# A change to a kernel

A Trainium2 kernel in raw Bass. Each change is traced through the code before it is run; then its result is given, and at the end why.

## The inputs

From the reference program:

~~~python
D_MODEL = 1024
BATCH = 1
SEQ = 256
DEPTH = 2
DEC_BATCH = 8
DEC_SEQ = 8
PAST_LEN = 2048
PAGE_SIZE = 128
D_RNN = D_MODEL
N_RNN_HEADS = 16
RNN_BLOCK = D_RNN // N_RNN_HEADS
RG_CONV_W = 4
RG_C = 8.0
D_CONV = D_MODEL
CC_CONV_W = 31
D_FF = 2816
N_EXPERTS = 8
TOP_K = 2
D_FF_EXPERT = 1408
N_DENSE = (DEPTH + 1) // 2
N_MOE = DEPTH // 2
D_IN = 2 * D_RNN + 2 * D_CONV + 2 * D_MODEL
EPS = 1e-6
kernel_name = "hybrid_rglru_conformer_adaln_moe_step"
_drawn_inputs = setup_inputs
def setup_inputs(seed: int = 0) -> dict:
    key = jax.random.key(seed)
    ks = iter(jax.random.split(key, 48))
    nrm = lambda shape, s: jax.random.normal(next(ks), shape, jnp.float32) * s
    D = D_MODEL
    u = jax.random.uniform(next(ks), (DEPTH, D_RNN), jnp.float32, 0.9, 0.999)
    a0 = u ** (1.0 / RG_C)
    rg_lambda = jnp.log(a0) - jnp.log1p(-a0)
    return {
        "x_prompt": nrm((BATCH, SEQ, D), 1.0),
        "x_sample": nrm((DEC_BATCH, DEC_SEQ, D), 1.0),
        "c_prompt": nrm((BATCH, D), 1.0),
        "c_sample": nrm((DEC_BATCH, D), 1.0),
        "state_rglru_h": nrm((DEPTH, DEC_BATCH, D_RNN), 0.5),
        "state_rglru_conv": nrm((DEPTH, DEC_BATCH, RG_CONV_W - 1, D_RNN), 1.0),
        "state_cconv": nrm((DEPTH, DEC_BATCH, CC_CONV_W - 1, D_CONV), 0.5),
        "ada_w": nrm((DEPTH, D, 6 * D), 0.5 * D ** -0.5),
        "ada_b": nrm((DEPTH, 6 * D), 0.02),
        "norm1_g": 1.0 + nrm((DEPTH, D), 0.02),
        "norm2_g": 1.0 + nrm((DEPTH, D), 0.02),
        "w_in": nrm((DEPTH, D, D_IN), D ** -0.5),
        "rg_conv_w": nrm((DEPTH, RG_CONV_W, D_RNN), RG_CONV_W ** -0.5),
        "rg_conv_b": nrm((DEPTH, D_RNN), 0.02),
        "rg_wa": nrm((DEPTH, N_RNN_HEADS, RNN_BLOCK, RNN_BLOCK), RNN_BLOCK ** -0.5),
        "rg_ba": nrm((DEPTH, D_RNN), 0.02),
        "rg_wx": nrm((DEPTH, N_RNN_HEADS, RNN_BLOCK, RNN_BLOCK), RNN_BLOCK ** -0.5),
        "rg_bx": nrm((DEPTH, D_RNN), 0.02),
        "rg_lambda": rg_lambda,
        "w_branch_a": nrm((DEPTH, D_RNN, D), D_RNN ** -0.5),
        "cc_dw_w": nrm((DEPTH, CC_CONV_W, D_CONV), CC_CONV_W ** -0.5),
        "cc_dw_b": nrm((DEPTH, D_CONV), 0.02),
        "cc_ln_g": 1.0 + nrm((DEPTH, D_CONV), 0.02),
        "cc_ln_b": nrm((DEPTH, D_CONV), 0.02),
        "w_branch_b": nrm((DEPTH, D_CONV, D), D_CONV ** -0.5),
        "b_branch_b": nrm((DEPTH, D), 0.02),
        "w_out": nrm((DEPTH, D, D), D ** -0.5),
        "ffn_w_gate": nrm((N_DENSE, D, D_FF), D ** -0.5),
        "ffn_w_up": nrm((N_DENSE, D, D_FF), D ** -0.5),
        "ffn_w_down": nrm((N_DENSE, D_FF, D), D_FF ** -0.5),
        "moe_router_w": nrm((N_MOE, D, N_EXPERTS), D ** -0.5),
        "moe_router_b": nrm((N_MOE, N_EXPERTS), 0.01),
        "moe_w_gate": nrm((N_MOE, N_EXPERTS, D, D_FF_EXPERT), D ** -0.5),
        "moe_w_up": nrm((N_MOE, N_EXPERTS, D, D_FF_EXPERT), D ** -0.5),
        "moe_w_down": nrm((N_MOE, N_EXPERTS, D_FF_EXPERT, D), D_FF_EXPERT ** -0.5),
        "final_norm_g": 1.0 + nrm((D,), 0.02),
    }
def setup_inputs(seed=0):
    import zlib
    import numpy as np
    out = dict(_drawn_inputs(seed))
    spreads = {}
    factors = {'rg_ba': 8.0, 'rg_bx': 3.862, 'final_norm_g': 2.953}
    for name, (base, spread) in spreads.items():
        noise = np.random.default_rng([zlib.crc32(name.encode()), seed]).standard_normal(out[name].shape)
        drawn = base * np.exp(spread * noise) if base else spread * noise
        out[name] = __import__('jax').numpy.asarray(drawn.astype(out[name].dtype))
    for name, factor in factors.items():
        out[name] = (out[name] * factor).astype(out[name].dtype)
    return out
~~~

## The kernel

This version passes the check below. Parts that the changes do not touch are left out, as marked.

~~~python
from contextlib import ExitStack
import concourse.bass as bass
from concourse import mybir
F32 = mybir.dt.float32
F32R = mybir.dt.float32r
BF16 = mybir.dt.bfloat16
I32 = mybir.dt.int32
ALU = mybir.AluOpType
ACT = mybir.ActivationFunctionType
AX = mybir.AxisListType
P = 128
DEPTH = 2
D = 1024
NT = D // P
TP = 256
NB, TS = 8, 8
T = TP + NB * TS
NSEQ = 1 + NB
KR, KC = 4, 31
PR, PC = KR - 1, KC - 1
XR_W = PR + TP + NB * (PR + TS)
U_W = PC + TP + NB * (PC + TS)
NF = 2816 // P
# ... lines 24 to 28 left out
RING = 4
PER_LAYER = 48 + 8 + 8 + 8
DENSE = 3 * NF
C_LAYER = (0, PER_LAYER + DENSE)
NCHUNK = 2 * PER_LAYER + DENSE
NSLICE = 12
MCH = 8 * 352
MRAW, MSPL = 4, 3
MPER = 12
GW, DW = FE // 4, D // 4
NBLK = 12
MDVE = 5 * MCH // 8
TT = (128, 128, 64)
_COL = {}
_n = 0
for _l in range(DEPTH):
    for _name, _w in (("n1g", NT), ("n2g", NT), ("rgw", KR * NT), ("rgb", NT), ("ba", NT), ("bx", NT),
                      ("lam", NT), ("ccw", KC * NT), ("ccb", NT), ("lng", NT), ("lnb", NT), ("bbb", NT),
# ... lines 47 to 60 left out
def build(nc, stream, ada, moe, cols_d, cst_d, wrg_d, x_d, rc_d, cc_d, y_o, h_o, rc_o, cc_o):
    with ExitStack() as ctx:
        def sem(name):
            return ctx.enter_context(nc.semaphore(name))
        at = [16512]
        def place(name, shape, dt, offset=None):
            size = 2 if dt == BF16 else 4
            for n in shape[1:]:
                size *= n
            if offset is None:
                offset = at[0]
                at[0] += (size + 31) // 32 * 32
            return nc.alloc_sbuf_tensor_at(name, shape, dt, offset=offset)
# ... lines 74 to 81 left out
        mod = [place(f"mod{l}", [P, 48, NSEQ], F32) for l in range(DEPTH)]
        modrow = place("modrow", [P, 512], F32)
        std = place("std", [P, T], F32)
        rstd = place("rstd", [P, T], F32)
        mean = place("mean", [P, T], F32)
        hlast = place("hlast", [P, NT, NSEQ], F32)
        rclast = place("rclast", [P, NT, NSEQ, PR], F32)
        nbi = place("nbi", [P, 2], I32)
        ebi = place("ebi", [P, NBLK], I32)
        o_xn = at[0]
# ... lines 92 to 94 left out
        tmp = place("tmp", [P, RING, T], F32)
# ... lines 96 to 100 left out
        o_arena = at[0]
        gy = place("gy", [P, NT, T], F32)
        sga = place("sga", [P, NT, T], F32)
        upad = place("upad", [P, NT, U_W], F32)
        o_xr = at[0]
        xrp = place("xrp", [P, NT, XR_W], F32)
        th = place("th", [P, NT, T], F32, o_xr)
        o_xc = at[0]
        xc = place("xc", [P, NT, T], F32)
        sgb = place("sgb", [P, NT, T], F32, o_xc)
        o_a = at[0]
# ... lines 112 to 114 left out
        bb = place("bb", [P, NT, T], F32)
        q_lo = place("q_lo", [P, NT, T], F32R, o_b)
        o_v = at[0]
        v = place("v", [P, NT, T], F32)
        assert o_v + 18432 <= 229344, o_v
# ... lines 120 to 126 stand in the diff
        mhi = place("mhi", [P, MSPL, MCH], F32R, o_arena)
        mlo = place("mlo", [P, MSPL, MCH], F32R, o_arena + MSPL * MCH * 4)
        assert o_arena + 2 * MSPL * MCH * 4 <= o_b
# ... lines 130 to 149 left out
        ps = [ctx.enter_context(nc.psum_tensor(f"ps{i}", [P, 512], F32)) for i in range(8)]
        def col(name, l, i):
            n = _COL[name, l] if l is not None else _COL[name]
            return cols[:, bass.ds(n + i, 1)]
        def cv(name, l, w):
            n = _COL[name, l] if l is not None else _COL[name]
            return cols[:, n:n + w]
# ... lines 157 to 161 left out
        rc_in = sem("rc_in")
        raw_landed = [sem(f"raw_landed{i}") for i in range(RING)]
        hi_ready = sem("hi_ready")
        lo_ready = sem("lo_ready")
# ... lines 166 to 172 stand in the diff
        mod_copied = sem("mod_copied")
        mod_ready = sem("mod_ready")
        csil_ready = sem("csil_ready")
        pad_ready = sem("pad_ready")
# ... lines 177 to 182 left out
        norm_ready = sem("norm_ready")
        rg_done = sem("rg_done")
        rg_sig = sem("rg_sig")
        rg_exp = sem("rg_exp")
        rg_sq = sem("rg_sq")
# ... lines 188 to 193 stand in the diff
        m_ready = sem("m_ready")
        dve_c = sem("dve_c")
# ... lines 196 to 228 left out
        def seg(buf, i, hist, off):
            w = hist + TS
            p0 = hist + TP
            prompt = buf[:, i, off:off + TP]
            s = buf[:, i, p0:p0 + NB * w].rearrange("p (b t) -> p b t", b=NB)[:, :, off:off + TS]
            return prompt, s
        def samples(ap):
            return ap[:, TP:T].rearrange("p (b t) -> p b t", b=NB)
# ... lines 237 to 240 left out
        def stages(l):
            c = C_LAYER[l]
            return dict(gg=c, xr=c + 16, yr=c + 24, ga=c + 32, ba=c + 40, gb=c + 48, bb=c + 56, wo=c + 64,
                        gu=c + 72, dn=c + 72 + 2 * NF)
# ... lines 245 to 251 stand in the diff
        R_REL, R_M = 560, 560 + 3 * NBLK * NE
        block = ctx.enter_context(nc.Block())
        @block.sync
        def _(e):
# ... lines 256 to 267 stand in the diff
            for c in range(RING):
                chunk(c, c)
            e.dma_start(wrg[:], wrg_d[0]).then_inc(wrg_in, 16)
            def run(c0, n):
                k, r = n // 4, n % 4
                if k:
                    with e.Fori(0, k) as g:
                        for j in range(4):
                            e.wait_ge(lo_ready, g * 4 + (c0 + j - RING + 1))
                            chunk(c0 + j, g * 4 + (c0 + j))
                for j in range(4 * k, n):
                    e.wait_ge(lo_ready, c0 + j - RING + 1)
                    chunk(c0 + j, c0 + j)
            def states(l):
                for i in range(NT):
                    for buf, h, src in ((xrp, PR, rc_d), (upad, PC, cc_d)):
# ... lines 284 to 292 stand in the diff
                e.wait_ge(st_ready, 2 * l + 2)
                e.dma_start(h_o[l], hlast[:]).then_inc(out_done, 16)
                e.wait_ge(tmp_used, T_BASE[l] + 16)
                e.dma_start(cc_o[l, :, :, 0, :], upad[:, :, TP:TP + PC]).then_inc(out_done, 16)
                for i in range(NT):
                    e.dma_start(cc_o[l, :, i, 1:NSEQ, :], upad[:, i, PC + TP:].rearrange(
                        "p (b t) -> p b t", b=NB)[:, :, TS:TS + PC]).then_inc(out_done, 16)
# ... lines 300 to 303 left out
            e.dma_start(adas[1][0][:], ada[NSLICE]).then_inc(ada_landed[0], 16)
# ... lines 305 to 307 left out
            e.wait_ge(norm_ready, 2 * NT)
            e.dma_start(adas[1][1][:], ada[NSLICE + 1]).then_inc(ada_landed[1], 16)
            with e.Fori(0, 5) as g:
                for h in range(2):
                    for j in range(4):
                        c = st0["gu"] + 4 + 4 * h + j
                        e.wait_ge(lo_ready, g * 8 + (c - RING + 1))
                        chunk(c, g * 8 + c)
                    e.wait_ge(ada_rows, g * 2 + (NSLICE + h + 1))
# ... lines 317 to 340 left out
            for i in range(NT):
                e.wait_ge(y_out, i + 1)
                e.dma_start(y_o[:, i, :], bb[:, i, :]).then_inc(out_done, 16)
            e.wait_ge(out_done, DEPTH * STORES + 16 * NT)
        @block.gpsimd
        def _(e):
# ... lines 347 to 349 left out
            def low(c_static, c):
                s = c_static % RING
                e.wait_ge(hi_ready, c + 1)
                e.tensor_tensor(wlo[:, s, :], raw[:, s, :], whi[:, s, :].bitcast(F32), ALU.subtract
                                ).then_inc(lo_ready, 1)
            def run(c0, n):
                k = n // 4
                with e.Fori(0, k) as g:
                    for j in range(4):
                        low(c0 + j, g * 4 + (c0 + j))
                for c in range(c0 + 4 * k, c0 + n):
                    low(c, c)
            def pads():
                e.memset(upad[:, :, 0:PC], 0.0).then_inc(pad_ready, 1)
# ... lines 364 to 376 stand in the diff
                e.tensor_tensor(mlo[:, s % MSPL, MDVE:], mraw[:, s % MRAW, MDVE:],
                                mhi[:, s % MSPL, MDVE:].bitcast(F32), ALU.subtract).then_inc(m_lo_pool, 1)
# ... lines 379 to 393 left out
        def _(e):
            def split_mm(out, w, x2, start, stop):
                e.matmul(out, w[0], x2[0], start=start, stop=False)
                e.matmul(out, w[0], x2[1], start=False, stop=False)
# ... lines 398 to 404 stand in the diff
                    if c_static - E_OFF[l] >= RING:
                        e.wait_ge(evac_done, c - (E_OFF[l] + 3))
                    for k in range(NT):
                        if ready is not None:
                            e.wait_ge(*ready(k))
                        mm = split_mm(ps[s][:, 0:T], wtile(s, k), (xs[0][:, k, :], xs[1][:, k, :]),
                                      k == 0, k == NT - 1)
                    mm.then_inc(chunk_done, 1)
                if ready is not None or n < 4:
                    for c in range(c0, c0 + min(n, 4)):
                        one(c, c, ready if c == c0 else None)
                    c0, n = c0 + 4, n - 4
                if n > 0:
# ... lines 418 to 423 stand in the diff
                for k in range(NT):
                    q = 32 * (k % 4)
                    mm = e.matmul(ps[5][q:q + 32, :], csil[:, k, :], mk[:, k, :], start=k < 4, stop=k >= 4)
                mm.then_inc(ada_rows, 1)
            def turn(s):
                e.wait_ge(row_copied, s + 2)
                e.wait_ge(mod_copied, s + 1)
                for j in range(4):
                    mm = e.matmul(ps[6][:, NSEQ * j:NSEQ * (j + 1)], modrow[:, j * P:(j + 1) * P],
                                  ct("sel", NSEQ), start=True, stop=True)
                mm.then_inc(ada_turned, 1)
            def stat(buf, waits):
# ... lines 436 to 440 left out
            def norm(n):
                stat(ab, {i: (sq_ready, NT * n + i + 1) for i in range(NT)})
            e.sem_inc(ada_turned, 1)
# ... lines 444 to 458 stand in the diff
                        e.wait_ge(conv_step, CONVS * l + 2 * (2 * 2 * KC) + 2 * 2 * KR * (i // 2 + 1))
                    for w in range(2):
# ... lines 461 to 463 left out
                        e.matmul(ps[4 + n % 4][:, 0:T], wrg[:, w, i, :], xc[:, i, :], start=True, stop=True
                                 ).then_inc(rg_done, 1)
                main(l, st["ga"], 8, xs)
# ... lines 467 to 472 stand in the diff
                main(l, st["gb"] + 6, 2, xs)
                main(l, st["bb"], 8, (q_hi, q_lo), lambda k: (v_ready, NT * l + k + 1))
# ... lines 475 to 483 stand in the diff
                            s = cs % RING
                            e.wait_ge(lo_ready, c + 1)
                            e.wait_ge(evac_done, c - 3)
                            for k in range(NT):
                                if first and j == 0:
                                    e.wait_ge(norm_ready, NT + k + 1)
# ... lines 490 to 503 stand in the diff
                        s = cs % RING
                        e.wait_ge(lo_ready, k + (st["dn"] + 1))
                        e.wait_ge(tmp_used, k * 2 + (T_GU + 2))
# ... lines 507 to 519 left out
            e.wait_ge(norm_ready, 3 * NT + 1)
# ... lines 521 to 616 left out
        def _(e):
            links = [0]
            def link(ins):
                links[0] += 1
                ins.then_inc(act_c, 1)
                e.wait_ge(act_c, links[0])
            def high(c_static, c):
                s = c_static % RING
                e.wait_ge(raw_landed[s], (c - c_static) * 4 + 16 * (c_static // RING + 1))
# ... lines 626 to 632 stand in the diff
                        e.wait_ge(tmp_used, c - c0_first + (t0 - RING + 1))
                    evac(c_static - c0_first, c - c0_first, ps[c_static % RING][:, 0:T]).then_inc(evac_done, 1)
                    if splits:
                        high(c_static + RING, c + RING)
                c0_first = c0
                if t0 == 0 or not splits or n < 4:
                    for c in range(c0, c0 + min(n, 4)):
                        one(c, c)
                    c0, n = c0 + 4, n - 4
                if n > 0:
# ... lines 643 to 648 stand in the diff
                e.wait_ge(ada_rows, s + 1)
                e.wait_ge(ada_turned, s + 1)
                e.activation(modrow[:], ps[5][:], ACT.Copy).then_inc(row_copied, 1)
            def mod_copy(l, s):
                e.wait_ge(ada_turned, s + 2)
                e.activation(mod[l][:, bass.ds((s - NSLICE * l) * 4, 4), :].rearrange("p a b -> p (a b)"),
                             ps[6][:, 0:4 * NSEQ], ACT.Copy).then_inc(mod_copied, 1)
            def square(n, i):
                if n == 4:
                    e.wait_ge(x_final, 1)
# ... lines 659 to 670 stand in the diff
                        e.activation(bb[:, i, :], bb[:, i, :], ACT.Copy, scale=col("fg", None, i)
                                     ).then_inc(y_out, 1)
                    return
                for i in range(NT):
                    e.wait_ge(xs_ready, NT * n + i + 1)
                    e.activation(bb[:, i, 0:TP], bb[:, i, 0:TP], ACT.Identity,
                                 scale=mod[l][:, 24 * k + 8 + i, 0:1], bias=mod[l][:, 24 * k + i, 0:1]
                                 ).then_inc(hn_ready, 1)
            e.sem_inc(row_copied, 1)
            e.sem_inc(mod_copied, 1)
            e.wait_ge(x_in, 48)
            e.wait_ge(const_ready, 3)
            e.activation(csil[:, :, 0:NSEQ], cv("c", None, NT * NSEQ).rearrange("p (k b) -> p k b", b=NSEQ),
                         ACT.Silu).then_inc(csil_ready, 1)
            for l in range(DEPTH):
# ... lines 686 to 692 stand in the diff
                high(c, c)
            for l in range(DEPTH):
# ... lines 695 to 703 stand in the diff
                    return e.activation(sa_of(xrp, i, PR), samples(p), ACT.Copy)
                def sa_of(buf, i, hist):
# ... lines 706 to 713 stand in the diff
                        e.wait_ge(rg_done, 2 * NT * l + n + 1)
                        e.activation(buf[:, i, :], ps[4 + n % 4][:, 0:T], ACT.Sigmoid, bias=col(b, l, i)
# ... lines 716 to 718 left out
                for i in range(NT):
                    e.activation(th[:, i, :], ab[:, i, :], ACT.Tanh, scale=sp8[:, l, i:i + 1])
                    ins = e.activation(ab[:, i, :], ab[:, i, :], ACT.Exp, scale=sp8[:, l, i:i + 1])
                ins.then_inc(rg_exp, 1)
# ... lines 723 to 731 left out
                e.activation(mean[:], ps[4][:, 0:T], ACT.Copy, scale=1.0 / D).then_inc(ln_act, 1)
# ... lines 733 to 737 left out
                e.activation(std[:], ps[4][:, 0:T], ACT.Sqrt, bias=eps[:], scale=1.0 / D).then_inc(std_ready, 1)
# ... lines 739 to 747 left out
                for j in range(4):
                    stage(l, st["wo"] + 4 + j, 1, lambda _, i, p: ev_tmp(j, i, p), t0=tb + 28 + j, splits=l == 0)
                    square(2 * l + 1, j)
# ... lines 751 to 773 stand in the diff
                    for c in range(st["dn"] + 20 + 4, st["dn"] + NF + 4):
                        high(c, c)
                    e.wait_ge(chunk_done, st["dn"] + NF)
                    for m in range(NT):
                        e.wait_ge(tmp_used, T_GU + 2 * NF + m - 3)
                        e.activation(tmp[:, m % RING, :], ps[m][:, 0:T], ACT.Copy).then_inc(evac_done, 1)
            def mhigh(b, q):
# ... lines 781 to 784 left out
                e.activation(mhi[:, s % MSPL, :], mraw[:, s % MRAW, :], ACT.Copy).then_inc(m_hi, 1)
# ... lines 786 to 799 left out
            def gathered(n):
                e.wait_ge(g_done, n + 1)
                for h in range(2):
                    ins = e.activation(xg_hi[:, 4 * h:4 * h + 4, :].rearrange("p a s -> p (a s)"), ps[6 + h][:],
# ... lines 804 to 836 left out
        def _(e):
            links = [0]
            def link(ins):
                links[0] += 1
                ins.then_inc(dve_c, 1)
                e.wait_ge(dve_c, links[0])
            def low(n, out, hi, src):
                return e.tensor_tensor(out, src, hi.bitcast(F32), ALU.subtract)
# ... lines 845 to 848 left out
            def norm(n, split):
                l, k = n // 2, n % 2
                e.wait_ge(std_ready, (1, 3, 4, 6, 7)[n])
                link(e.reciprocal(rstd[:], std[:]))
                if n == 4:
                    for i in range(NT):
                        e.tensor_tensor(bb[:, i, :], x[:, i, :], rstd[:], ALU.mult).then_inc(xs_ready, 1)
                    return
# ... lines 857 to 862 stand in the diff
                                     ALU.add))
                if not split:
                    e.sem_inc(norm_ready, 1)
                else:
                    for i in range(NT):
                        e.wait_ge(hn_ready, NT * n + i + 1)
# ... lines 869 to 901 stand in the diff
                link(e.tensor_tensor(samples(src), samples(src), bc_t(mod[l][:, k + i, 1:]), ALU.mult))
                e.tensor_tensor(samples(x[:, i, :]), samples(x[:, i, :]), samples(src), ALU.add
# ... lines 904 to 923 left out
            flat = lambda buf: buf[:].rearrange("p i t -> p (i t)")
# ... lines 925 to 931 stand in the diff
                def make_u(i):
                    e.wait_ge(evac_done, st["gg"] - eo + 2 * i + 2)
                    s = 2 * i % RING
                    pr, sa = seg(upad, i, PC, PC)
                    e.tensor_tensor(pr, tmp[:, s, 0:TP], tmp[:, s + 1, 0:TP], ALU.mult)
                    e.tensor_tensor(sa, samples(tmp[:, s, :]), samples(tmp[:, s + 1, :]), ALU.mult
                                    ).then_inc(tmp_used, 2)
                make_u(0)
                make_u(1)
# ... lines 941 to 952 stand in the diff
                e.tensor_copy(rclast[:, :, 1:, :], xrp[:, :, PR + TP:].rearrange(
                    "p i (b t) -> p i b t", b=NB)[:, :, :, TS:TS + PR]).then_inc(st_ready, 1)
                e.wait_ge(tmp_used, tb + 16)
                def decay():
# ... lines 957 to 961 left out
                def recur():
                    e.wait_ge(rg_root, l + 1)
                    link(e.tensor_tensor(flat(bb), flat(bb), flat(th), ALU.mult))
                    first = lambda buf: samples8(buf)[:, :, :, 0]
# ... lines 966 to 969 left out
                    e.memset(first(ab), 0.0).then_inc(dve_c, 1)
# ... lines 971 to 975 left out
                    e.tensor_copy(hlast[:, :, 1:], samples8(xc)[:, :, :, TS - 1]).then_inc(st_ready, 1)
                    e.wait_ge(evac_done, st["yr"] - eo + NT)
                    for h in range(2):
                        half = lambda buf: buf[:, 4 * h:4 * h + 4, :].rearrange("p i t -> p (i t)")
# ... lines 980 to 987 stand in the diff
                link(e.reciprocal(rstd[:], std[:]))
                for i in range(NT):
                    e.tensor_tensor(v[:, i, :], v[:, i, :], rstd[:], ALU.mult).then_inc(ln_cent, 1)
                for i in range(NT):
                    e.wait_ge(ln_act, 10 * l + 2 + i + 1)
                    link(e.tensor_copy(q_hi[:, i, :], v[:, i, :]))
                    low(1, q_lo[:, i, :], q_hi[:, i, :], v[:, i, :]).then_inc(v_ready, 1)
                link(e.tensor_tensor(flat(gy), flat(gy), flat(sga), ALU.mult))
                for i in range(NT):
                    e.wait_ge(evac_done, st["bb"] - eo + i + 1)
                    tm = tmp[:, i % RING, :]
                    link(e.tensor_tensor(tm, tm, sgb[:, i, :], ALU.mult))
                    e.tensor_tensor(sgb[:, i, :], tm, gy[:, i, :], ALU.add).then_inc(tmp_used, 1)
                    e.wait_ge(tmp_used, tb + 16 + i + 1)
                    link(e.tensor_copy(xn_hi[:, i, :], sgb[:, i, :]))
                    low(1, xn_lo[:, i, :], xn_hi[:, i, :], sgb[:, i, :]).then_inc(m_ready, 1)
                for i in range(NT):
                    e.wait_ge(evac_done, st["wo"] - eo + i + 1)
                    residual(l, 16, i, tmp[:, i % RING, :], tmp_used)
                norm(2 * l + 1, l == 0)
                if l == 0:
                    for f in range(NF):
                        e.wait_ge(evac_done, st["gu"] + 2 * f + 2)
# ... lines 1011 to 1018 left out
            R = lambda off, n: route[:, off:off + n]
# ... lines 1020 to 1079 left out
            slot = R(R_C, 24)
# ... lines 1081 to 1104 left out
            def pick(b):
                for t, m in enumerate(TT):
                    ins = e.tensor_scalar(sm[0:m, t, :], ct("iota", P)[0:m, :],
                                          colpos[0:m, t, bass.ds(b, 1)], None, ALU.is_equal)
                ins.then_inc(s_ready, 1)
            def tokens(n):
                e.wait_ge(xg_hi_ready, n + 1)
                for h in range(2):
                    ins = low(1, xg_lo[:, 4 * h:4 * h + 4, :].rearrange("p a s -> p (a s)"),
# ... lines 1114 to 1121 left out
            def expert(b, more):
# ... lines 1123 to 1126 left out
                for t, m in enumerate(TT):
                    ins = e.tensor_scalar(wc[0:m, t, :], ct("iota", P)[0:m, :], colpos[0:m, t, bass.ds(b, 1)],
# ... lines 1129 to 1133 left out
                for q in range(MPER):
# ... lines 1135 to 1140 left out
                    if q == 8:
                        for n, (bank, w) in enumerate(((4, 512), (0, 512), (1, 384))):
# ... lines 1143 to 1145 left out
                            ins = low(1, lo, hi, ps[bank][:, 0:w])
# ... lines 1147 to 1167 left out
def kernel(**a):
# ... lines 1169 to 1172 left out
    def tiles(w):
        k, m = w.shape
        return w.reshape(k // P, P, m // P, P).transpose(2, 1, 0, 3).reshape(m // P, P, k)
    def slices(w, n):
# ... lines 1177 to 1181 left out
    parts = []
# ... lines 1183 to 1191 left out
    ada = np.concatenate([slices(a["ada_w"][l], 512) for l in range(DEPTH)]).reshape(DEPTH * NSLICE, P, NT, 512)
# ... lines 1193 to 1229 left out
    ins = [nc.dram_tensor("in_" + k, v.shape, F32, kind="ExternalInput").ap() for k, v in arrays.items()]
# ... lines 1231 to 1240 left out
~~~

## The check

Each version is built for the chip and then run in the instruction-level simulator with its race detector on. The run must end, and the outputs must be finite and agree with the reference within bounds. A version can fail by a data race, a semaphore race, a deadlock, NaN or inf, wrong values, a read of memory that it has not written, or a refusal by the build. The simulator fills memory that was never written with NaN and refuses most reads of bytes that still belong to an earlier tile.

## Change 1, to the kernel above

~~~diff
--- before.py
+++ after.py
@@ -120,7 +120,10 @@
         h_hi = place("h_hi", [P, NF, T], F32R, o_arena)
         h_lo = place("h_lo", [P, NF, T], F32R, o_arena + NF * T * 4)
         assert o_arena + 2 * NF * T * 4 <= o_a
-        adas = [[place(f"ada0_{i}", [P, NT, 512], F32, o_arena + 16384 * i) for i in range(4)],
+        NA = 4
+        assert NA * 512 == 2 * D and o_arena + 49152 <= o_a
+        adas = [[place(f"ada0_{i}", [P, NT, 512], F32, o) for i, o in enumerate(
+                    (o_arena, o_arena + 16384, o_arena + 32768, o_v, o_a))],
                 [place("ada1_0", [P, NT, 512], F32, o_v), place("ada1_1", [P, NT, 512], F32, o_a)]]
         mraw = place("mraw", [P, MRAW, MCH], F32, o_ring)
         assert MRAW * MCH * 4 <= o_arena - o_ring
@@ -166,7 +169,7 @@
         chunk_done = sem("chunk_done")
         evac_done = sem("evac_done")
         tmp_used = sem("tmp_used")
-        ada_landed = [sem(f"ada_landed{i}") for i in range(4)]
+        ada_landed = [sem(f"ada_landed{i}") for i in range(5)]
         ada_rows = sem("ada_rows")
         row_copied = sem("row_copied")
         ada_turned = sem("ada_turned")
@@ -188,6 +191,7 @@
         rg_root = sem("rg_root")
         q_ready = sem("q_ready")
         conv_step = sem("conv_step")
+        pool_step = sem("pool_step")
         ln_cent = sem("ln_cent")
         ln_act = sem("ln_act")
         v_ready = sem("v_ready")
@@ -245,7 +249,8 @@
         E_OFF = (0, NF - NT)
         T_BASE = (0, 16 + 8 + 8 + 2 * NF + NT)
         T_GU = 32
-        CONVS = 2 * NT * (KR + KC)
+        NV = NT - 1
+        CONVS = 2 * NT * KR + 2 * NV * KC
         STORES = 16 * (3 + NT)
         R_SEL, R_P, R_T, R_W, R_C, R_N, R_BASE = 0, 24, 48, 64, 88, 112, 144
         R_A, R_B = 160, 352
@@ -256,12 +261,8 @@
             e.dma_start(cols[:], cols_d).then_inc(x_in, 16)
             e.dma_start(cst[:], cst_d).then_inc(x_in, 16)
             e.dma_start(x[:], x_d).then_inc(x_in, 16)
-            for s in range(4):
+            for s in range(NA):
                 e.dma_start(adas[0][s][:], ada[s]).then_inc(ada_landed[s], 16)
-            with e.Fori(0, NSLICE // 4 - 1) as g:
-                for s in range(4):
-                    e.wait_ge(ada_rows, g * 4 + s + 1)
-                    e.dma_start(adas[0][s][:], ada[g * 4 + s + 4]).then_inc(ada_landed[s], 16)
             def chunk(c_static, c):
                 s = c_static % RING
                 e.dma_start(raw[:, s, :], stream[c]).then_inc(raw_landed[s], 16)
@@ -284,9 +285,19 @@
                         e.dma_start(buf[:, i, h + TP:].rearrange("p (b t) -> p b t", b=NB)[:, :, 0:h],
                                     src[l, :, i]).then_inc(rc_in, 16)
             st0, st1 = stages(0), stages(1)
-            e.wait_ge(ada_rows, NSLICE)
+            e.wait_ge(ada_rows, NA)
             states(0)
-            run(RING, st0["bb"] - RING)
+            e.wait_ge(norm_ready, NT)
+            e.dma_start(adas[0][NA][:], ada[NA]).then_inc(ada_landed[NA], 16)
+            run(RING, 4)
+            with e.Fori(0, NSLICE - NA - 1) as g:
+                e.wait_ge(ada_rows, g + (NA + 1))
+                e.dma_start(adas[0][NA][:], ada[g + (NA + 1)]).then_inc(ada_landed[NA], 16)
+                for j in range(4):
+                    e.wait_ge(lo_ready, g * 4 + (8 + j - RING + 1))
+                    chunk(j, g * 4 + (8 + j))
+            c_next = 8 + 4 * (NSLICE - NA - 1)
+            run(c_next, st0["bb"] - c_next)
             def store_states(l):
                 e.wait_ge(st_ready, 2 * l + 1)
                 e.dma_start(rc_o[l], rclast[:]).then_inc(out_done, 16)
@@ -364,13 +375,34 @@
                 e.memset(xrp[:, :, 0:PR], 0.0).then_inc(pad_ready, 1)
             for c in range(4):
                 low(c, c)
-            e.wait_ge(ada_rows, NSLICE)
+            e.wait_ge(ada_rows, NA)
             pads()
+            def conv_tap(l, k):
+                for part, src, out in zip((0, 1), seg(upad, NV, PC, k), (v[:, NV, 0:TP], samples(v[:, NV, :]))):
+                    if k == 0:
+                        ins = e.tensor_scalar(out, src, col("ccw", l, NV), col("ccb", l, NV), ALU.mult, ALU.add)
+                    else:
+                        e.wait_ge(pool_step, 2 * KC * l + 2 * (k - 1) + part + 1)
+                        ins = e.scalar_tensor_tensor(out=out, in0=src, scalar=col("ccw", l, k * NT + NV),
+                                                     in1=out, op0=ALU.mult, op1=ALU.add)
+                    ins.then_inc(pool_step, 1)
+            def mixer(l):
+                st = stages(l)
+                run(st["gg"] + 4, 16)
+                e.wait_ge(rc_in, 16 * 2 * NT * (l + 1))
+                e.wait_ge(pad_ready, 2 * (l + 1))
+                e.wait_ge(tmp_used, T_BASE[l] + 16)
+                for k in range(KC):
+                    low(st["gg"] + 20 + k, st["gg"] + 20 + k)
+                    conv_tap(l, k)
+                low(st["gg"] + 20 + KC, st["gg"] + 20 + KC)
+            mixer(0)
             g1 = stages(1)["gg"]
-            run(4, g1)
+            run(20 + KC + 1, g1 + 4 - (20 + KC + 1))
             e.wait_ge(chunk_done, g1)
             pads()
-            run(g1 + 4, NCHUNK - g1 - 4)
+            mixer(1)
+            run(g1 + 20 + KC + 1, NCHUNK - (g1 + 20 + KC + 1))
             def mlow(b, q):
                 s = q % MPER
                 e.wait_ge(m_hi, b * MPER + (q + 1))
@@ -398,7 +430,7 @@
                 return e.matmul(out, w[1], x2[0], start=False, stop=stop)
             def wtile(s, u):
                 return whi[:, s, u * P:(u + 1) * P], wlo[:, s, u * P:(u + 1) * P]
-            def main(l, c0, n, xs, ready=None):
+            def main(l, c0, n, xs, ready=None, slices=None):
                 def one(c_static, c, ready=None):
                     s = c_static % RING
                     e.wait_ge(lo_ready, c + 1)
@@ -418,6 +450,10 @@
                     with e.Fori(0, n // 4) as g:
                         for j in range(4):
                             one(c0 + j, g * 4 + (c0 + j))
+                            if slices is not None and j == 1:
+                                turn(g + slices)
+                        if slices is not None:
+                            rows(NA, g + (slices + 1), g * 16 + 32, adas[0][NA])
             def rows(slot, s, n_landed, mk):
                 e.wait_ge(ada_landed[slot], n_landed)
                 e.wait_ge(row_copied, s + 1)
@@ -444,15 +480,23 @@
             e.sem_inc(sc_done, 1)
             e.wait_ge(x_in, 48)
             e.wait_ge(csil_ready, 1)
-            with e.Fori(0, NSLICE // 4) as g:
-                for slot in range(4):
-                    rows(slot, g * 4 + slot, g * 16 + 16, adas[0][slot])
-                    turn(g * 4 + slot)
+            norm(0)
+            for slot in range(NA):
+                rows(slot, slot, 16, adas[0][slot])
+                turn(slot)
             for l in range(DEPTH):
                 st = stages(l)
-                norm(2 * l)
+                if l:
+                    norm(2 * l)
                 xs = (xn_hi, xn_lo)
-                main(l, st["gg"], 32, xs, lambda k: (norm_ready, NT * 2 * l + k + 1))
+                main(l, st["gg"], 4, xs, lambda k: (norm_ready, NT * 2 * l + k + 1))
+                if l == 0:
+                    rows(NA, NA, 16, adas[0][NA])
+                    main(l, st["gg"] + 4, 28, xs, None, NA)
+                    turn(NSLICE - 1)
+                    e.wait_ge(mod_copied, NSLICE + 1)
+                else:
+                    main(l, st["gg"] + 4, 28, xs)
                 e.wait_ge(wrg_in, 16 * (l + 1))
                 for i in range(NT):
                     if i % 2 == 0:
@@ -467,6 +511,7 @@
                 main(l, st["ba"], 8, (q_hi, q_lo), lambda k: (q_ready, 2 * l + k // 4 + 1))
                 main(l, st["gb"], 2, xs)
                 e.wait_ge(conv_step, CONVS * (l + 1))
+                e.wait_ge(pool_step, 2 * KC * (l + 1))
                 stat(v, {})
                 main(l, st["gb"] + 2, 4, xs)
                 stat(th, {0: (ln_act, 10 * l + 2)})
@@ -475,9 +520,8 @@
                 main(l, st["wo"], 8, xs, lambda k: (m_ready, NT * l + k + 1))
                 norm(2 * l + 1)
                 if l == 0:
-                    rows(0, NSLICE, 16 * 4, adas[1][0])
-                    turn(NSLICE)
-                    def four(g8, h, first):
+                    rows(0, NSLICE, 16 * 2, adas[1][0])
+                    def four(g8, h, first, s):
                         for j in range(4):
                             cs = st["gu"] + 4 * h + j
                             c = g8 + cs
@@ -490,14 +534,15 @@
                                 mm = split_mm(ps[s][:, 0:T], wtile(s, k), (xn_hi[:, k, :], xn_lo[:, k, :]),
                                               k == 0, k == NT - 1)
                             mm.then_inc(chunk_done, 1)
-                    four(0, 0, True)
-                    rows(1, NSLICE + 1, 16 * 4, adas[1][1])
-                    turn(NSLICE + 1)
+                            if j == 1:
+                                turn(s)
+                    four(0, 0, True, NSLICE)
+                    rows(1, NSLICE + 1, 16 * 2, adas[1][1])
                     with e.Fori(0, 5) as g:
                         for h in range(2):
-                            four(g * 8 + 4, h, False)
-                            rows(h, g * 2 + (NSLICE + 2 + h), g * 16 + 16 * 5, adas[1][h])
-                            turn(g * 2 + (NSLICE + 2 + h))
+                            four(g * 8 + 4, h, False, g * 2 + (NSLICE + 1 + h))
+                            rows(h, g * 2 + (NSLICE + 2 + h), g * 16 + 16 * 3, adas[1][h])
+                    turn(2 * NSLICE - 1)
                     e.wait_ge(evac_done, st["dn"])
                     e.wait_ge(mod_copied, 2 * NSLICE + 1)
                     def down(cs, k, start, stop):
@@ -626,7 +671,7 @@
                 if c_static >= RING:
                     e.wait_ge(chunk_done, c - (RING - 1))
                 e.activation(whi[:, s, :], raw[:, s, :], ACT.Copy).then_inc(hi_ready, 1)
-            def stage(l, c0, n, evac, t0=None, splits=True):
+            def stage(l, c0, n, evac, t0=None, splits=True, slices=None):
                 def one(c_static, c):
                     e.wait_ge(chunk_done, c + 1)
                     if t0 is not None and c_static - c0_first + t0 >= RING:
@@ -643,6 +688,10 @@
                     with e.Fori(0, n // 4) as g:
                         for j in range(4):
                             one(c0 + j, g * 4 + (c0 + j))
+                            if slices is not None and j == 1:
+                                mod_copy(0, g + slices)
+                        if slices is not None:
+                            ada_copy(g + (slices + 1))
             def tile(buf, i):
                 return buf[:, bass.ds(i, 1), :].rearrange("p a t -> p (a t)")
             def ada_copy(s):
@@ -659,12 +708,17 @@
                 elif n:
                     e.wait_ge(tmp_used, (0, T_GU, T_BASE[1], T_BASE[1] + T_GU)[n] - (NT - 1 - i))
                 e.activation(ab[:, i, :], x[:, i, :], ACT.Square).then_inc(sq_ready, 1)
-            def norm(n, i0=0):
-                l, k = n // 2, n % 2
+            def norm_std(n, i0=0):
                 for i in range(i0, NT):
                     square(n, i)
                 e.wait_ge(stat_done, (0, 3, 4, 7, 8)[n] + 1)
                 e.activation(std[:], ps[4][:, 0:T], ACT.Sqrt, bias=eps[:], scale=1.0 / D).then_inc(std_ready, 1)
+            def norm(n, i0=0):
+                l, k = n // 2, n % 2
+                if n:
+                    norm_std(n, i0)
+                else:
+                    e.wait_ge(mod_ready, 1)
                 if n == 4:
                     for i in range(NT):
                         e.wait_ge(xs_ready, NT * n + i + 1)
@@ -686,7 +740,8 @@
                 link(e.activation(small[:, 0, l, :], cv("lam", l, NT), ACT.Abs))
             for l in range(DEPTH):
                 e.activation(small[:, 1, l, :], small[:, 0, l, :], ACT.Exp, scale=-1.0).then_inc(csil_ready, 1)
-            with e.Fori(0, NSLICE) as s:
+            norm_std(0)
+            for s in range(NA):
                 ada_copy(s)
                 mod_copy(0, s)
             for c in range(RING):
@@ -695,9 +750,12 @@
                 st = stages(l)
                 tb = T_BASE[l]
                 norm(2 * l)
-                stage(l, st["gg"], 16,
-                      lambda j, i, p: e.activation(tmp[:, j % RING, :], p, ACT.Sigmoid if j % 2 == 0 else ACT.Copy),
-                      t0=tb)
+                ev_gg = lambda j, i, p: e.activation(tmp[:, j % RING, :], p, ACT.Sigmoid if j % 2 == 0 else ACT.Copy)
+                stage(l, st["gg"], 4, ev_gg, t0=tb)
+                if l == 0:
+                    ada_copy(NA)
+                first = lambda n: NA + n if l == 0 else None
+                stage(l, st["gg"] + 4, 12, ev_gg, t0=tb + 4, slices=first(0))
                 def evac_xr(j, i, p):
                     e.activation(xrp[:, bass.ds(i, 1), PR:PR + TP].rearrange("p a t -> p (a t)"), p[:, 0:TP],
                                  ACT.Copy)
@@ -706,8 +764,11 @@
                     w = hist + TS
                     row = buf[:, bass.ds(i, 1), hist + TP:hist + TP + NB * w].rearrange("p a w -> p (a w)")
                     return row.rearrange("p (b t) -> p b t", b=NB)[:, :, hist:hist + TS]
-                stage(l, st["xr"], 8, evac_xr)
-                stage(l, st["yr"], 8, lambda j, i, p: e.activation(tile(gy, i), p, ACT.Gelu_apprx_tanh))
+                stage(l, st["xr"], 8, evac_xr, slices=first(3))
+                stage(l, st["yr"], 8, lambda j, i, p: e.activation(tile(gy, i), p, ACT.Gelu_apprx_tanh),
+                      slices=first(5))
+                if l == 0:
+                    mod_copy(0, NSLICE - 1)
                 for i in range(NT):
                     for w, (buf, b) in enumerate(((ab, "ba"), (bb, "bx"))):
                         n = 2 * i + w
@@ -751,23 +812,23 @@
                 norm(2 * l + 1, 4)
                 if l == 0:
                     ada_copy(NSLICE)
-                    mod_copy(1, NSLICE)
                     gu = lambda j, i, p: e.activation(tmp[:, j % RING, :], p, ACT.Silu if j % 2 == 0 else ACT.Copy)
-                    def four(g8, c0):
+                    def four(g8, c0, s):
                         for j in range(4):
                             c = g8 + (c0 + j)
                             e.wait_ge(chunk_done, c + 1)
                             e.wait_ge(tmp_used, c + (T_GU - st["gu"] - RING + 1))
                             gu(j, None, ps[(c0 + j) % RING][:, 0:T]).then_inc(evac_done, 1)
                             high(c0 + j + RING, c + RING)
-                    four(0, st["gu"])
+                            if j == 1:
+                                mod_copy(1, s)
+                    four(0, st["gu"], NSLICE)
                     ada_copy(NSLICE + 1)
-                    mod_copy(1, NSLICE + 1)
                     with e.Fori(0, 5) as g:
                         for h in range(2):
-                            four(g * 8, st["gu"] + 4 + 4 * h)
+                            four(g * 8, st["gu"] + 4 + 4 * h, g * 2 + (NSLICE + 1 + h))
                             ada_copy(g * 2 + (NSLICE + 2 + h))
-                            mod_copy(1, g * 2 + (NSLICE + 2 + h))
+                    mod_copy(1, 2 * NSLICE - 1)
                     with e.Fori(0, NF // 4) as g:
                         for j in range(4):
                             high(st["dn"] + 4 + j, g * 4 + (st["dn"] + 4 + j))
@@ -857,6 +918,8 @@
                 for i in range(NT):
                     e.tensor_tensor(bb[:, i, 0:TP], x[:, i, 0:TP], rstd[:, 0:TP], ALU.mult).then_inc(xs_ready, 1)
                 link(e.tensor_tensor(bb[:, :, TP:T], x[:, :, TP:T], bc_tiles(rstd[:, TP:T], T - TP), ALU.mult))
+                if n == 0:
+                    finish_mod(0, 0, 2 * NT)
                 link(e.tensor_tensor(samples8(bb), samples8(bb), bc_seq(mod[l][:, 24 * k + 8:24 * k + 16, 1:]),
                                      ALU.mult))
                 link(e.tensor_tensor(samples8(bb), samples8(bb), bc_seq(mod[l][:, 24 * k:24 * k + 8, 1:]),
@@ -869,33 +932,36 @@
                         link(e.tensor_copy(xn_hi[:, i, :], bb[:, i, :]))
                         low(1, xn_lo[:, i, :], xn_hi[:, i, :], bb[:, i, :]).then_inc(norm_ready, 1)
             conv_n = [0]
-            def conv(l, K, pair, srcs, dst, w, b, between=None):
+            def conv(l, K, tiles, srcs, dst, w, b, between=None):
                 for k in range(K):
                     if between and k in between:
                         between[k]()
-                    for t in range(2):
-                        i = 2 * pair + t
+                    for i in tiles:
                         pr, sa = seg(srcs, i, K - 1, k)
                         for src, out in ((pr, dst[:, i, 0:TP]), (sa, samples(dst[:, i, :]))):
                             if k == 0:
                                 ins = e.tensor_scalar(out, src, col(w, l, i), col(b, l, i), ALU.mult, ALU.add)
                             else:
-                                e.wait_ge(conv_step, conv_n[0] - 3)
+                                e.wait_ge(conv_step, conv_n[0] - (2 * len(tiles) - 1))
                                 ins = e.scalar_tensor_tensor(out=out, in0=src, scalar=col(w, l, k * NT + i),
                                                              in1=out, op0=ALU.mult, op1=ALU.add)
                             ins.then_inc(conv_step, 1)
                             conv_n[0] += 1
-            def finish_mod(l):
-                e.wait_ge(mod_copied, NSLICE * (l + 1) + 1)
+            def finish_mod(l, a, b):
+                e.wait_ge(mod_copied, NSLICE * l + b // 4 + 1)
                 m = mod[l]
-                link(e.tensor_tensor(m[:], m[:], cv("adab", l, 48).unsqueeze(2).broadcast_to([P, 48, NSEQ]), ALU.add))
+                link(e.tensor_tensor(m[:, a:b, :], m[:, a:b, :], cv("adab", l, 48)[:, a:b].unsqueeze(2).broadcast_to(
+                    [P, b - a, NSEQ]), ALU.add))
                 for k, g in ((8, "n1g"), (32, "n2g")):
-                    e.scalar_tensor_tensor(out=m[:, k:k + 8, :], in0=m[:, k:k + 8, :], scalar=1.0,
-                                           in1=cv(g, l, NT).unsqueeze(2).broadcast_to([P, NT, NSEQ]),
-                                           op0=ALU.add, op1=ALU.mult).then_inc(mod_ready, 1)
+                    if a <= k < b:
+                        e.scalar_tensor_tensor(out=m[:, k:k + 8, :], in0=m[:, k:k + 8, :], scalar=1.0,
+                                               in1=cv(g, l, NT).unsqueeze(2).broadcast_to([P, NT, NSEQ]),
+                                               op0=ALU.add, op1=ALU.mult).then_inc(mod_ready, 1)
                 for k in (16, 40):
-                    e.tensor_scalar(m[:, k:k + 8, :], m[:, k:k + 8, :], 1.0, None, ALU.add).then_inc(mod_ready, 1)
-                e.wait_ge(mod_ready, 4 * (l + 1))
+                    if a <= k < b:
+                        e.tensor_scalar(m[:, k:k + 8, :], m[:, k:k + 8, :], 1.0, None, ALU.add
+                                        ).then_inc(mod_ready, 1)
+                e.wait_ge(mod_ready, 4 * l + (1 if b <= 16 else 4))
             def residual(l, k, i, src, last):
                 e.scalar_tensor_tensor(out=x[:, i, 0:TP], in0=src[:, 0:TP], scalar=mod[l][:, k + i, 0:1],
                                        in1=x[:, i, 0:TP], op0=ALU.mult, op1=ALU.add)
@@ -925,7 +991,8 @@
             for l in range(DEPTH):
                 st = stages(l)
                 tb, eo = T_BASE[l], E_OFF[l]
-                finish_mod(l)
+                if l:
+                    finish_mod(l, 0, 48)
                 norm(2 * l, True)
                 if l == 0:
                     e.wait_ge(pad_ready, 2)
@@ -941,12 +1008,12 @@
                 e.wait_ge(rc_in, 16 * 2 * NT * (l + 1))
                 e.wait_ge(pad_ready, 2 * (l + 1))
                 e.wait_ge(tmp_used, tb + 4)
-                conv(l, KC, 0, upad, v, "ccw", "ccb", {7 * n: (lambda i=n + 1: make_u(i)) for n in range(1, 5)})
+                conv(l, KC, (0, 1), upad, v, "ccw", "ccb", {7 * n: (lambda i=n + 1: make_u(i)) for n in range(1, 5)})
                 e.wait_ge(tmp_used, tb + 12)
-                conv(l, KC, 1, upad, v, "ccw", "ccb", {4: lambda: make_u(6), 11: lambda: make_u(7)})
+                conv(l, KC, (2, 3), upad, v, "ccw", "ccb", {4: lambda: make_u(6), 11: lambda: make_u(7)})
                 e.wait_ge(evac_done, st["xr"] - eo + NT)
                 for pair in range(NT // 2):
-                    conv(l, KR, pair, xrp, xc, "rgw", "rgb")
+                    conv(l, KR, (2 * pair, 2 * pair + 1), xrp, xc, "rgw", "rgb")
                 if l:
                     e.wait_ge(out_done, STORES * l)
                 e.tensor_copy(rclast[:, :, 0, :], xrp[:, :, TP:TP + PR])
@@ -980,8 +1047,9 @@
                         link(e.tensor_tensor(half(gy), half(gy), half(xc), ALU.mult))
                         link(e.tensor_copy(half(q_hi), half(gy)))
                         low(1, half(q_lo), half(q_hi), half(gy)).then_inc(q_ready, 1)
-                conv(l, KC, 2, upad, v, "ccw", "ccb", {20: decay, 25: recur})
-                conv(l, KC, 3, upad, v, "ccw", "ccb")
+                conv(l, KC, (4, 5, 6), upad, v, "ccw", "ccb", {14: decay, 18: recur})
+                if l == 0:
+                    finish_mod(0, 2 * NT, 48)
                 e.wait_ge(ln_act, 10 * l + 1)
                 e.tensor_tensor(v[:], v[:], bc_tiles(mean[:], T), ALU.subtract).then_inc(ln_cent, 1)
                 e.wait_ge(std_ready, 3 * l + 2)
~~~

### Trace

1. Hunks in order.
- `adas[0]`: five 16384-byte tiles at `o_arena`, +16384, +32768, `o_v`, `o_a`. `ada_landed` grows to 5.
- `pool_step` is added. `CONVS` becomes 2\*8\*4 + 2\*7\*31 = 498.
- SP: four slices load early and slices 4..11 stream through `adas[0][4]` among the chunks.
- Pool: `conv_tap`/`mixer` compute tile 7 of `v`.
- PE: `main` gains `slices`, `norm(0)` moves ahead of the rows, a `pool_step` wait is added, and `four` gains parameter `s` and an inner `turn(s)`.
- ACT: `stage` gains `slices`, `norm_std` is split out, `gg` is split 4+12, and `four` gains `s`.
- DVE: `conv` takes tile tuples, and `finish_mod` takes a range.

2. Space. `gy` 10240, `sga` 10240, `upad` 8\*590\*4 = 18880, `xrp` 8\*347\*4 = 11104 and `xc` 10240 put `o_a` at or above arena+60704, so 49152 fits. `o_v`+16384 is under the asserted `o_v`+18432. Tile 4 at `o_a` covers what `adas[1][1]` already covers: `ab` and part of `bb`.

3. Does the load of slice 4 overwrite live `ab`/`bb`? SP waits `norm_ready, NT`, which comes after `low` has read every `bb` tile. ACT next writes `ab`/`bb` after `rg_done`, and PE issues those matmuls after `turn(NSLICE - 1)`. Slices 0..3 are read before `ada_rows` reaches 4, and both `states(0)` and the pads wait for that. Closed.

4. Layer-0 slices. SP trip g waits `ada_rows` g+5, loads slice g+5, then chunks 8+4g..11+4g. PE trip g (0..6) does `turn(g+4)` and `rows(4, g+5, 16g+32)`. g=0 needs 32 and g=6 needs 128, which is slice 11, the eighth load. `c_next` = 36, leaving 20 chunks up to 56. For SP trip 0, `rows` of slice 4 needs only chunks 0..3 first, so no cycle forms. ACT handles mod 4,5,6 in `gg`, 7,8 in `xr`, 9,10 in `yr`, then 11, and its `ada_copy` calls in those loops run 5..11. The counts match.

5. In the ACT `gg` split, t0=4 gives a wait of c-4+4-3 = c-3, which is 1 at c=4. `make_u(0)` adds 2. Slot and parity hold because the shift is 4.

6. `finish_mod(0,0,16)` waits `mod_copied` 5 and raises `mod_ready` to 1. ACT waits for 1 before using mod columns 0..15. The 16..48 call waits 13 and adds three, giving 4. Layer 1 waits 25 and reaches 8. Later copies write columns 16 and up, disjoint from the first call.

7. DVE convolution: 124+124+64+186 = 498, equal to `CONVS`. With three tiles, `conv_n - 5` requires the increment six operations back, the same output's previous tap. The `rg` waits use 248+16 for the first pair, unchanged.

8. Pool. Tap k part 0 waits 2(k-1)+1 and part 1 waits 2k, so each reads its finished accumulator. The total is 62 per layer. `upad` tile 7 is complete at `tmp_used` 16, because `make_u(7)` makes the last +2. Chunks 16..19 are lowered before that wait, and the last tap follows `low(50)`, whose high half follows evacuation of chunk 46. PE has passed chunk 49 when it waits `pool_step`, so no cycle forms. PE's wait covers the `stat(v)` read. The operands are SBUF only; the Trainium skill does not say whether this fused operation is refused on this engine.

9. The layer-0 FFN load counts. `ada_landed[0]` is 16 from slice 0 and 32 after slice 12, matching `16 * 2`. Fori trip 0 waits 48 and trip 4 waits 112. These agree.

10. Which slice does `turn(s)` in PE's `four` name? The signature is `four(g8, h, first, s)` and the call is `four(0, 0, True, NSLICE)`. Inside the `j` loop the retained line `s = cs % RING` rebinds the same local before `turn(s)`. With `gu` = 72 and j=1, cs=73 and s=1. With h=1, cs=77 and s=1 again. Every such call is therefore `turn(1)`, which waits `row_copied, 3` and `mod_copied, 2`, both met since the first slices.

11. Does something else order that turn? `rows(0, NSLICE, ...)` finishes bank 5 and raises `ada_rows` to 13. ACT's `ada_copy(NSLICE)` waits for 13 and then writes all of `modrow`. Meanwhile PE does chunks 72 and 73, waiting on `lo_ready` 73 and 74, `evac_done` 69 and 70 and `norm_ready` up to 16. The first two concern work ACT issued in the `wo` stage; the norm contributions from ACT precede `ada_copy`. None follows the `modrow` copy. The intended `row_copied` value was 14. So PE matmuls read `modrow[:, j * P:(j + 1) * P]` while ACT may be writing it.

12. A middle trip: g=2, h=0 should turn slice 17 with `row_copied` 19. The j=1 chunk's `evac_done` wait reaches only the preceding group's j=1 evacuation, while `ada_copy` follows that group's j=3. Still unordered. On trip 4, h=1 the value is again 1. Only the final `turn(2 * NSLICE - 1)`, outside `four`, has true waits.

13. Could this be a hang? `turn` still increments `ada_turned` once, so ACT's `mod_copy(1, s)` is satisfied and the counts stay whole. ACT's own `four` does not rebind `s`. Bank 6 loses its intended `mod_copied` guard too. Stale values in `mod[1]` could follow, but the unordered access comes first.

14. Forecast: layer 0's mixer looks sound. At the first FFN group the shadowed `s` removes the only wait between ACT's `modrow` write and PE's read. The race detector should report this on any schedule, before value comparison. The Pool operation's legality is the lesser doubt.

Verdict before the run: it fails with a data race (chance of passing: 4 in 100).

### Result

The version was refused by the build.

~~~text
ValueError: I-929: Engine Pool is invalid for TensorScalarPtr instruction. Must be DVE. A scalar_tensor_tensor runs only on the Vector engine (DVE), and the compiler refuses the program. Use nc.vector.scalar_tensor_tensor
  line 356, in build: @block.gpsimd
  line 399, in _: mixer(0)
  line 397, in mixer: conv_tap(l, k)
  line 386, in conv_tap: ins = e.scalar_tensor_tensor(out=out, in0=src, scalar=col("ccw", l, k * NT + NV),
~~~

## Trying a fix

The message says that the Pool engine may not run a `scalar_tensor_tensor`, which belongs to the Vector engine. `conv_tap` sits in the `gpsimd` block. At k=0 its two `tensor_scalar` calls are accepted; at k=1 `mixer(0)` reaches the added fused multiply-add, and the build stops. A repair that keeps tile `NV` on Pool needs accepted operations, here a `tensor_scalar` product into scratch, then a `tensor_tensor` add, with a wait between. `mean` serves as scratch, because ACT writes it only after `stat(v, {})`, which follows PE's `pool_step` wait, and DVE has finished with the previous layer's values. The slip of steps 10 to 12 is mended too: in PE's `four`, `s = cs % RING` shadows the slice number before `turn(s)`.

~~~diff
--- before.py
+++ after.py
@@ -193,4 +193,5 @@
         conv_step = sem("conv_step")
         pool_step = sem("pool_step")
+        pool_prod = sem("pool_prod")
         ln_cent = sem("ln_cent")
         ln_act = sem("ln_act")
@@ -379,11 +380,14 @@
             pads()
             def conv_tap(l, k):
-                for part, src, out in zip((0, 1), seg(upad, NV, PC, k), (v[:, NV, 0:TP], samples(v[:, NV, :]))):
+                for part, src, out, prod in zip((0, 1), seg(upad, NV, PC, k), (v[:, NV, 0:TP], samples(v[:, NV, :])),
+                                                (mean[:, 0:TP], samples(mean[:]))):
                     if k == 0:
                         ins = e.tensor_scalar(out, src, col("ccw", l, NV), col("ccb", l, NV), ALU.mult, ALU.add)
                     else:
-                        e.wait_ge(pool_step, 2 * KC * l + 2 * (k - 1) + part + 1)
-                        ins = e.scalar_tensor_tensor(out=out, in0=src, scalar=col("ccw", l, k * NT + NV),
-                                                     in1=out, op0=ALU.mult, op1=ALU.add)
+                        e.wait_ge(pool_step, 2 * KC * l + 2 * k + part)
+                        e.tensor_scalar(prod, src, col("ccw", l, k * NT + NV), None, ALU.mult
+                                        ).then_inc(pool_prod, 1)
+                        e.wait_ge(pool_prod, 2 * (KC - 1) * l + 2 * (k - 1) + part + 1)
+                        ins = e.tensor_tensor(out, out, prod, ALU.add)
                     ins.then_inc(pool_step, 1)
             def mixer(l):
@@ -522,5 +526,5 @@
                 if l == 0:
                     rows(0, NSLICE, 16 * 2, adas[1][0])
-                    def four(g8, h, first, s):
+                    def four(g8, h, first, turned):
                         for j in range(4):
                             cs = st["gu"] + 4 * h + j
@@ -536,5 +540,5 @@
                             mm.then_inc(chunk_done, 1)
                             if j == 1:
-                                turn(s)
+                                turn(turned)
                     four(0, 0, True, NSLICE)
                     rows(1, NSLICE + 1, 16 * 2, adas[1][1])
~~~

Pool keeps only operation kinds that it already builds. Each tap waits for every earlier add, 2k+part in its layer, and for its own product, 60 per layer, while `pool_step` still ends at 62 per layer. `turn(turned)` restores the waits for slices 12 to 22. The remaining risks are a left-out use of `mean`, a lifetime or wait in left-out lines, and a fault in the reworked slice schedule that the build refusal hid. The printed orders make these moderate. Chance of passing: 77 in 100.

The patched version passed the check.

The run confirms that the build accepts the split taps and that the patched version passes; it was not run on a chip. For the check, the patch cures the fault and keeps tile `NV` on Pool. It gives up the overlap of a tap's two parts, since each product waits for every earlier add, a little more order than needed. That no left-out line uses `mean` during the taps rests on the run alone, since those lines are not printed. The `turned` rename was not run alone, so it is not proven necessary.

## Why change 1 failed

The rule that decides the case comes from the message: on any engine but the Vector engine the build refuses the fused instruction, wherever its operands lie. Before the change every printed `scalar_tensor_tensor` stood in the DVE block, and the printed Pool code used only `memset` and `tensor_tensor`, so no printed line broke that rule.

The second fault rests on the code, not on a run of its own. A parameter that the body rebinds before its use loses the caller's value, so a wait computed from it names the rebound value. Before the change `turn` was called outside `four`, with the slice number written out, and waited for the copy that it needed.

On a chip. The build refuses this version, so no program exists and nothing reaches a chip.

The trace in hindsight. Step 8 went wrong. It reached the right instruction, left its legality on Pool open and moved on; step 14 ranked it "the lesser doubt". That gave too much weight to the operands being in SBUF. Before the change the printed Pool code used only `memset` and `tensor_tensor`, while every other printed `scalar_tensor_tensor` sat in the DVE block. That was a warning, though not proof of the rule. The ranking was also wrong in kind: a refusal while building precedes any race. So step 14's forecast of a report by the race detector, and the verdict of a data race, named the wrong failure.

Steps 10 to 12 hold on recount: `turn(s)` is `turn(1)`, waiting `row_copied` 3 where 14 was intended for slice 12. That race is likely, but no run showed it, because the build stopped first. The patched version lacks it: the parameter is `turned` and the call is `turn(turned)`. The other counts (498, 60704 bytes, the `ada_landed` values) recount correctly.

To carry over. When a change moves work from the Vector engine to Pool, check each instruction's engine legality first, `scalar_tensor_tensor` above all, since the build refuses it on Pool before any race can be met. An unanswered legality question on a new operand or engine should weigh at least as much as a later race.
